# A change to a kernel

A Trainium2 kernel in Tile for eight cores. Each change is traced through the code before it is run; then its result is given, and at the end why.

## The inputs

From the reference program:

~~~python
D_MODEL = 1024
BATCH = 1
SEQ = 1024
DEPTH = 1
CHUNK = 64
N_MEM = 256
EPS = 1e-6
ROPE_THETA = 10000.0
NEG = -1e30
A_HEADS = 4
A_DK = 64
A_DV = 2 * A_DK
A_QK_W = A_HEADS * 2 * A_DK
A_WIDTH = A_HEADS * A_DV
Q_BLOCK = 128
B_HEADS = 8
B_DH = 64
B_WIDTH = B_HEADS * B_DH
B_LEFT_CHUNKS = 8
B_MAX_REL = 256
X_HEADS = 4
X_DH = D_MODEL // X_HEADS
D_FF = -(-(8 * D_MODEL) // (3 * 256)) * 256
OFF_QA = 0
OFF_KA = OFF_QA + A_QK_W
OFF_VA = OFF_KA + A_QK_W
OFF_QB = OFF_VA + A_WIDTH
OFF_KB = OFF_QB + B_WIDTH
OFF_VB = OFF_KB + B_WIDTH
OFF_GA = OFF_VB + B_WIDTH
OFF_GB = OFF_GA + D_MODEL
IN_COLS = OFF_GB + D_MODEL
kernel_name = "hybrid_diffattn_chunkband_memxattn_swiglu"
_drawn_inputs = setup_float32
def setup_float32(seed: int = 0) -> dict:
    key = jax.random.key(0)
    ks = jax.random.split(key, 24)
    nrm = lambda k, shape, sc: jax.random.normal(k, shape, jnp.float32) * sc
    gain = lambda k, shape: 1.0 + 0.05 * jax.random.normal(k, shape, jnp.float32)
    L = DEPTH
    return {
        "x": nrm(ks[0], (BATCH, SEQ, D_MODEL), 1.0),
        "mem": nrm(ks[1], (BATCH, N_MEM, D_MODEL), 1.0),
        "norm_mix_g": gain(ks[2], (L, D_MODEL)),
        "w_in": nrm(ks[3], (L, D_MODEL, IN_COLS), D_MODEL ** -0.5),
        "lam_q1": nrm(ks[4], (L, A_DK), 0.1),
        "lam_k1": nrm(ks[5], (L, A_DK), 0.1),
        "lam_q2": nrm(ks[6], (L, A_DK), 0.1),
        "lam_k2": nrm(ks[7], (L, A_DK), 0.1),
        "subln_g": gain(ks[8], (L, A_DV)),
        "rel_bias": nrm(ks[9], (L, B_HEADS, 2 * B_MAX_REL + 1), 0.1),
        "w_up_a": nrm(ks[10], (L, A_WIDTH, D_MODEL), A_WIDTH ** -0.5),
        "w_up_b": nrm(ks[11], (L, B_WIDTH, D_MODEL), B_WIDTH ** -0.5),
        "w_out": nrm(ks[12], (L, D_MODEL, D_MODEL), D_MODEL ** -0.5),
        "norm_cross_g": gain(ks[13], (L, D_MODEL)),
        "norm_mem_g": gain(ks[14], (L, D_MODEL)),
        "w_cq": nrm(ks[15], (L, D_MODEL, D_MODEL), D_MODEL ** -0.5),
        "w_ckv": nrm(ks[16], (L, D_MODEL, 2 * D_MODEL), D_MODEL ** -0.5),
        "w_co": nrm(ks[17], (L, D_MODEL, D_MODEL), D_MODEL ** -0.5),
        "norm_ffn_g": gain(ks[18], (L, D_MODEL)),
        "w_gate_up": nrm(ks[19], (L, D_MODEL, 2 * D_FF), D_MODEL ** -0.5),
        "w_down": nrm(ks[20], (L, D_FF, D_MODEL), D_FF ** -0.5),
        "norm_final_g": gain(ks[21], (D_MODEL,)),
    }
def setup_float32(seed=0):
    import zlib
    import numpy as np
    out = dict(_drawn_inputs(seed))
    spreads = {}
    factors = {'lam_k1': 4.019,
     'lam_q2': 4.261,
     'rel_bias': 8.0,
     'norm_cross_g': 8.0,
     'norm_mem_g': 7.287,
     'norm_ffn_g': 8.0}
    for name, (base, spread) in spreads.items():
        noise = np.random.default_rng([zlib.crc32(name.encode()), seed]).standard_normal(out[name].shape)
        drawn = base * np.exp(spread * noise) if base else spread * noise
        out[name] = __import__('jax').numpy.asarray(drawn.astype(out[name].dtype))
    for name, factor in factors.items():
        out[name] = (out[name] * factor).astype(out[name].dtype)
    return out
def setup_inputs():
    return {k: jnp.asarray(v).astype(jnp.bfloat16) for k, v in setup_float32(0).items()}
~~~

## The kernel

This version passes the check below. Parts that the changes do not touch are left out, as marked.

~~~python
import numpy as np
import ml_dtypes
from concourse import mybir, bass
from concourse.libnrt import PhysicalAddress, logical_to_physical_core_id, get_dma_mask_from_physical
I32 = mybir.dt.int32
BF = mybir.dt.bfloat16
H = mybir.dt.float16
FR = mybir.dt.float32r
F32 = mybir.dt.float32
ACTF = mybir.ActivationFunctionType
ALU = mybir.AluOpType
AX = mybir.AxisListType
EPS = 1e-6
LAM_INIT = 0.8 - 0.6
def input_shard_spec():
    rows = (None, ("core_a", "core_b", "hbm"), None)
    return {"rel_bias": rows, "x": rows, "w_down": (None, None, "hbm"), "norm_final_g": ("hbm",)}
def _route(arm, src, dst):
    base = arm.logical - arm.logical % 8
    ps, pd = (logical_to_physical_core_id(base + r, 0) for r in (src, dst))
    pa = PhysicalAddress.from_phys(pd, node_id=arm.pa.node_id)
    return pa.rid, pa.pnc, get_dma_mask_from_physical(ps, pd)
# ... lines 23 to 28 left out
    lo = (np.arange(1024) % 128) < 64
# ... lines 30 to 40 left out
def kernel(tc, ins, outs):
    nc = tc.nc
    G8 = [list(range(8))]
# ... lines 44 to 49 left out
    def kp(w, n0=None, n1=None):
        a = w[0].rearrange("(k p) n -> p k n", p=128)
        return a if n0 is None else a[:, :, n0:n1]
    P = tc.tile_pool(name="P", bufs=1)
    pp = P.__enter__()
    PS = tc.tile_pool(name="PS", bufs=1, space=bass.MemoryType.PSUM)
    ps = PS.__enter__()
    def big():
        return ps.tile([128, 1024], F32, tag="big", bufs=3, name="big")
    def sm():
        return ps.tile([128, 512], F32, tag="sm", bufs=2, name="sm")
    def pst(dt):
        return ps.tile([128, 1024], dt, tag="sm", bufs=2, name="pst")
    def wtile(name, dt=BF):
        return pp.tile([128, 8, 1024], dt, tag="W", bufs=8, name=name)
# ... lines 65 to 70 left out
    CH = [(i * 512, min(512, 2816 - i * 512)) for i in range(6)]
    W_gu = {}
    Gr = pp.tile([128, 8, 256], H, name="Gr")
    yAr = pp.tile([128, 8, 128], H, name="yAr")
    yBr = pp.tile([128, 8, 64], H, name="yBr")
    KVr = pp.tile([128, 8, 512], H, name="KVr")
    cm = pp.tile([128, 256], BF, name="cm")
    ident, anti = cm[:, 0:128], cm[:, 128:256]
    id16 = pp.tile([128, 128], H, name="id16")
    id2 = pp.tile([128, 128], BF, name="id2")
    wz = pp.tile([128, 512], BF, name="wz")
    id2h = pp.tile([128, 128], H, name="id2h")
    zero = pp.tile([128, 128], H, name="zero")
    ones = pp.tile([128, 128], H, name="ones")
    onec = pp.tile([128, 1], BF, name="onec")
    gmx = pp.tile([8, 128], BF, name="gmx")
    grow = pp.tile([24, 128], BF, name="grow")
    gf = pp.tile([128, 4, 8], F32, name="gf")
    gb = pp.tile([128, 2, 8], BF, name="gb")
    xoT = pp.tile([128, 8, 128], BF, name="xoT")
    x1T = pp.tile([128, 8, 128], H, name="x1T")
    subg = pp.tile([128, 1], BF, name="subg")
    subf = pp.tile([128, 1], F32, name="subf")
    gfin = pp.tile([128, 512], BF, name="gfin")
    lamt = pp.tile([128, 4, 64], BF, name="lamt")
    lam = pp.tile([128, 8], F32, name="lam")
    EN = mybir.EngineType
    MS = tc.manual_schedule(engines={EN.PE, EN.Activation, EN.DVE, EN.SP, EN.Pool})
# ... lines 99 to 102 left out
    EP = tc.tile_pool(name="E", bufs=1)
    ep = EP.__enter__()
    tab = ep.tile([64, 2, 1024], H, name="tab")
    dgx = ep.tile([128, 128], H, name="dgx")
    x_own = ep.tile([128, 1024], BF, tag="xo", name="x_own")
    rs_own = ep.tile([128, 1], F32, name="rs_own")
    e1 = ep.tile([1, 384], BF, name="e1")
    e1h = ep.tile([1, 768], H, name="e1h")
    e1c = ep.tile([1, 1], F32, name="e1c")
    TB = ep.tile([128, 384], H, name="TB")
    QA = ep.tile([128, 1024], H, name="QA")
    KA = ep.tile([128, 1024], H, name="KA")
    QB = ep.tile([128, 1024], H, name="QB")
    KB = ep.tile([128, 1024], H, name="KB")
    NMA = ep.tile([128, 8, 65], H, name="NMA")
    NMB = ep.tile([128, 8], H, name="NMB")
    VV = ep.tile([128, 8, 193], H, name="VV")
    V_own = xall[:, 7, 512:1024].bitcast(H)
    yB_s = ep.tile([128, 8, 64], H, name="yB_s")
    mraw = xall[:, 0:2, :]
    mT = xall[:, 2:4, :].bitcast(H).rearrange("p a (b f) -> p (a b) f", f=256)
    DR = tc.tile_pool(name="DR", bufs=1, space=bass.MemoryType.DRAM)
    dr = DR.__enter__()
    extd = dr.tile([1, 768], H, name="extd")
    gated = dr.tile([8, 16], H, name="gated")
# ... lines 128 to 137 left out
    for i, off in enumerate([0, 1536, 512, 2048]):
        nc.sync.dma_start(out=Win[:, :, i * 64:(i + 1) * 64], in_=wi[:, :, bass.ds(pid * 64 + off, 64)])
    def load_w(W, n, ks=(0, 2, 4, 6)):
        for a in ks:
            b = a + (1 if len(ks) in (3, 5) else 2)
            nc.sync.dma_start(out=W[:, a:b, :], in_=kp(ins[n])[:, a:b, :])
    def load_gu(j, us=(0, 1), ks=(0, 4)):
        o, n = CH[j]
        if j not in W_gu:
            W_gu[j] = wtile(f"W_gu{j}").rearrange("p k (u n) -> p k u n", u=2)
        for u in us:
            for a in ks:
                b = a + (2 if ks == (0, 2) else 4)
                nc.sync.dma_start(out=W_gu[j][:, a:b, u, 0:n], in_=kp(ins["w_gate_up"], u * 2816 + o, u * 2816 + o + n)[:, a:b])
    gates = []
    def gate(ap):
        gates.append(1)
        nc.sync.dma_start(out=gated[len(gates):len(gates) + 1, :], in_=ap)
    epst = pp.tile([128, 2], F32, name="epst")
    ms0 = ep.tile([128, 8], F32, name="ms0")
    hs = ep.tile([128, 8, 128], H, tag="ys", name="hs")
# ... lines 159 to 164 left out
    def rsqrt_(y, m, eps, n=1):
        w = pool["s"].tile([128, 3, n], F32, tag="nw", bufs=3, name="nw")
# ... lines 167 to 170 left out
        for c in (3.0, 12.0):
# ... lines 172 to 177 left out
            nc.vector.scalar_tensor_tensor(dst, w[:, 2], c, w[:, 1], ALU.subtract, ALU.mult)
    def transp(src, dst, ev):
        p = pst(BF)
        for k in range(8):
            nc.tensor.transpose(p[:, k * 128:(k + 1) * 128], src[:, k * 128:(k + 1) * 128], ident)
        pr = p[:].rearrange("p (k f) -> p k f", k=8)
        if ev == "dve":
            nc.vector.tensor_copy(dst[:, :, :], pr)
        else:
            nc.scalar.copy(dst[:, :, :], pr)
    nc.scalar.activation(ms0[:, 7:8], epst[:, 1:2], ACTF.Sqrt)
    def v3(ap, k=4):
        return ap.rearrange("p (k f) -> p k f", k=k)
    def warm(n):
        p = big()
        for _ in range(n):
            nc.tensor.matmul(p[:, 0:512], wz[:, 0:128], wz[:], start=True, stop=True)
    KS = ((0, 2), (2, 5), (5, 8))
    def norm_T(src, dg, dst, gain, a, b):
        p = sm()
        for k in range(a, b):
            nc.tensor.matmul(p[:, (k - a) * 128:(k - a + 1) * 128], src[:, k * 128:k * 128 + 128], dg, start=True, stop=True)
        nc.vector.tensor_tensor(dst[:, a:b, :], v3(p[:, 0:(b - a) * 128], b - a), gain[:, a:b].unsqueeze(2).to_broadcast([128, b - a, 128]), ALU.mult)
# ... lines 201 to 213 left out
    for i, (a, b) in enumerate(KS):
        norm_T(x_own, dgx[:], hs, gf[:, 0], a, b)
        inc = cc.remote_dma_broadcast_einops(hT[:, :, a * 128:b * 128], hs[:, a:b, :].rearrange("p k f -> p (k f)"), remote_sem=cc.sems[4 + i], repeat="R p f -> S p R f")
        cc.wait_inc(cc.sems[4 + i], inc, acquire=[hT[:, :, a * 128:b * 128]])
    nc.vector.memset(QA[:], 0.0)
    nc.vector.memset(KA[:], 0.0)
# ... lines 220 to 226 left out
    for tile_, side, a, b, row in mask_rows:
# ... lines 228 to 246 left out
    nc.sync.dma_start(out=Win[:, :, 832:960], in_=wk[:, :, bass.ds(pid * 128 + 1024, 128)])
    for i, n in enumerate(["w_up_a", "w_up_b"]):
        for a in (0, 2):
            nc.sync.dma_start(out=W_ups[:, i * 4 + a:i * 4 + a + 2, :], in_=kp(ins[n])[:, a:a + 2, :])
    load_w(W_out, "w_out")
    load_w(W_cq, "w_cq")
    cosT, sinT = tab[:, 0], tab[:, 1]
    raw, pqk = {}, {}
    def proj(half, blk, ks):
        for k in ks:
            nc.tensor.matmul(pqk[half, blk], W_qk[:, k, blk * 128:(blk + 1) * 128], hv[:, half * 4:half * 4 + 4, k, :], start=(k == 0), stop=(k == 7))
    def rcopy(half, blk):
        raw[half, blk] = ep.tile([128, 512], H, tag="raw", bufs=3, name="raw")
        nc.scalar.copy(raw[half, blk][:], pqk[half, blk])
    def rope(half, blk):
        hs_ = slice(half * 512, half * 512 + 512)
        A, B = ((QA, QB), (KA, KB))[blk]
        p = raw[half, blk]
        r1 = ep.tile([64, 512], H, tag="r1", name="r1")
        r2 = ep.tile([64, 512], H, tag="r2", name="r2")
        nc.vector.tensor_tensor(r1[:], p[0:64, :], cosT[:, hs_], ALU.mult)
        nc.vector.tensor_tensor(r2[0:32, :], p[32:64, :], sinT[32:64, hs_], ALU.mult)
        nc.vector.tensor_tensor(r2[32:64, :], p[0:32, :], sinT[0:32, hs_], ALU.mult)
        nc.vector.tensor_tensor(A[0:64, hs_], r1[:], r2[:], ALU.add)
        nc.gpsimd.tensor_copy(B[64:128, hs_], p[64:128, :])
    blocks = [(0, 0), (0, 1), (1, 0), (1, 1)]
    warm(1)
    pgf = sm()
    nc.tensor.matmul(pgf[:, 0:24], grow[:], ident[0:24, 0:24], start=True, stop=True)
    nc.vector.tensor_copy(gf[:, 1:4].rearrange("p a k -> p (a k)"), pgf[:, 0:24])
    warm(1)
# ... lines 278 to 288 left out
    yA_s = ep.tile([128, 8, 128], H, tag="ys", name="yA_s")
    rsm = ep.tile([128, 2], F32, name="rsm")
    rsl = ep.tile([128, 2], F32, name="rsl")
    rsh = ep.tile([128, 2], H, name="rsh")
    rbm = ep.tile([128, 256], F32, name="rbm")
    dgm = ep.tile([128, 2, 2, 128], H, name="dgm")
    def mem_stats(t):
        nc.scalar.activation(xall[:, 5, :], mraw[:, t, :], ACTF.Square, scale=0.5, accum_out=ms0[:, t + 2:t + 3])
    def mem_rstd():
        nc.scalar.activation(rsl[:], ms0[:, 2:4], ACTF.Sqrt, scale=1.0 / 256, bias=epst[:, 0:1])
        nc.scalar.activation(ms0[:, 6:7], epst[:, 1:2], ACTF.Exp)
        nc.vector.reciprocal(rsm[:], rsl[:])
        nc.gpsimd.tensor_copy(rsh[:], rsm[:])
        nc.gpsimd.tensor_tensor(rsl[:], rsm[:], rsh[:], ALU.subtract)
        for t in range(2):
            nc.gpsimd.tensor_scalar(dgm[:, 0, t], id16[:], rsm[:, t:t + 1], None, ALU.mult)
            nc.gpsimd.tensor_scalar(dgm[:, 1, t], id16[:], rsl[:, t:t + 1], None, ALU.mult)
    nc.gpsimd.memset(zero[:], 0.0)
    nc.gpsimd.tensor_scalar(id2h[:], ident, 2.0, None, ALU.mult)
    nc.gpsimd.tensor_scalar(id2[:], ident, 2.0, None, ALU.mult)
    nc.gpsimd.tensor_scalar(gb[:, 0], gf[:, 2, :], 0.5, None, ALU.mult)
    nc.gpsimd.tensor_copy(gb[:, 1], gf[:, 3, :])
    PTA = [ep.tile([128, 1024 - 128 * kt], H, name=f"PTA{kt}") for kt in range(8)]
    def pieces(lo, hi, step=512):
        c = lo
        while c < hi:
            n = min(hi, (c // step + 1) * step)
            yield c, n
            c = n
    def max_A(t):
        w = (t + 1) * 128
        p = big()
        for a, b in pieces(0, w):
            nc.tensor.matmul(p[:, a:b], QA[:, t * 128:(t + 1) * 128], KA[:, a:b], start=True, stop=True)
        nc.vector.tensor_reduce(NMA[:, t, 64:65], p[:, 0:w], AX.X, ALU.max, negate=True)
    def max_B(t):
        k0 = max(0, t - 4)
        w = (t + 1 - k0) * 128
        p = big()
        for a, b in pieces(0, w):
            nc.tensor.matmul(p[:, a:b], QB[:, t * 128:(t + 1) * 128], KB[:, k0 * 128 + a:k0 * 128 + b], start=True, stop=False)
        for kt in range(max(0, t - 2), t + 1):
            d = t - kt
            o = (kt - k0) * 128
            nc.tensor.matmul(p[:, o:o + 128], TB[:, d * 128:(d + 1) * 128], anti, start=False, stop=(o + 128 == w or (o + 128) % 512 == 0))
        nc.vector.tensor_reduce(NMB[:, t:t + 1], p[:, 0:w], AX.X, ALU.max, negate=True)
    def v_proj(t):
        p = sm()
        for i in range(2):
            for k in range(8):
                nc.tensor.matmul(p[:, i * 128:i * 128 + 128], hv[:, t + i, k, :], W_vv[:, k, :], start=(k == 0), stop=(k == 7))
        pv_ = p[:, 0:256].rearrange("p (t f) -> p t f", t=2)
        nc.scalar.copy(v3(V_own, 8)[:, t:t + 2, :], pv_[:, :, 0:64])
        nc.scalar.copy(VV[:, t:t + 2, 129:193], pv_[:, :, 64:128])
    def v_swap():
        for arm in tc.SwitchCoreId([EN.Pool], n=128):
            me = arm.logical % 8
            rid, pnc, mask = _route(arm, me, me ^ 1)
            cc.remote_dma_fused([bass.RemoteDMATransfer(srcs=[bass.Src(V_own)], dsts=[bass.Dst(V_par, rid=rid, pnc=pnc, write_sem=cc.sems[7].sem)], dma_engine_mask=mask)])
        nc.gpsimd.tensor_copy(VV[:, :, 64:128], v3(V_own, 8))
    def v_take():
        cc.wait_inc(cc.sems[7], 16, acquire=[V_par])
        nc.gpsimd.tensor_copy(VV[:, :, 0:64], v3(V_par, 8))
    def aug_A(hq):
        p = sm()
        for i in range(4):
            t = hq * 4 + i
            nc.tensor.matmul(p[0:65, i * 128:(i + 1) * 128], NMA[:, t, :], ident, start=True, stop=True)
        nc.scalar.copy(QA[64:65, hq * 512:(hq + 1) * 512], p[64:65, :])
    def aug_B(hq):
        p = big() if hq else sm()
        for i in range(4):
            t = hq * 4 + i
            nc.tensor.matmul(p[0:1, i * 128:(i + 1) * 128], NMB[:, t:t + 1], ident, start=True, stop=True)
        nc.scalar.copy(QB[0:1, hq * 512:(hq + 1) * 512], p[0:1, 0:512])
    def mem_T(t, a):
        p = pst(BF)
        for k in range(4):
            c = (a * 4 + k) * 128
            nc.tensor.transpose(p[:, k * 128:(k + 1) * 128], mraw[:, t, c:c + 128], ident)
        nc.vector.tensor_tensor(mT[:, a * 4:a * 4 + 4, t * 128:(t + 1) * 128], v3(p[:, 0:512]), gf[:, 1, a * 4:a * 4 + 4].unsqueeze(2).to_broadcast([128, 4, 128]), ALU.mult)
    def mem_rb():
        p = sm()
        for i in range(2):
            nc.tensor.matmul(p[:, 0:256], ones[:], dgm[:, i], start=(i == 0), stop=(i == 1))
        nc.scalar.copy(rbm[:], p[:, 0:256])
    def mem_k():
        p = big()
        for k in range(8):
            nc.tensor.matmul(p[:, 0:256], W_kv[:, k, 0:128], mT[:, k, :], start=(k == 0), stop=(k == 7))
        return p
    def mem_v():
        p2 = big()
        for t in range(2):
            for k in range(8):
                nc.tensor.matmul(p2[:, t * 128:(t + 1) * 128], mT[:, k, t * 128:(t + 1) * 128], W_kv[:, k, 128:256], start=(k == 0), stop=(k == 7))
        return p2
    def mem_kv_ev(p, p2):
        KV_s = ep.tile([128, 512], H, tag="xo", name="KV_s")
        for t in range(2):
            nc.scalar.activation(KV_s[:, 256 + t * 128:384 + t * 128], p2[:, t * 128:(t + 1) * 128], ACTF.Copy, scale=rsm[:, t:t + 1])
        nc.vector.tensor_tensor(KV_s[:, 0:256], p[:, 0:256], rbm[:], ALU.mult)
        inc = cc.remote_dma_broadcast_einops(KVr[:], KV_s[:], remote_sem=cc.sems[3], repeat="R p f -> S p R f")
        cc.wait_inc(cc.sems[3], inc, acquire=[KVr[:]])
    v_proj(0)
    v_proj(2)
# ... lines 395 to 404 left out
    PTB = []
    def PTB_tiles():
        lo = ep.tile([128, 3, 640], H, name="PTB_lo")
        PTB.extend(lo[:, kt, :] for kt in range(3))
        PTB.extend(ep.tile([128, 128 * (min(kt + 4, 7) - kt + 1)], H, name=f"PTB{kt}") for kt in range(3, 8))
        G.append(ep.tile([128, 8, 256], H, name="G_s"))
    G = []
    def st_A(kt):
        w = 1024 - kt * 128
        p = big()
        for a, b in pieces(0, w):
            nc.tensor.matmul(p[:, a:b], KA[:, kt * 128:(kt + 1) * 128], QA[:, kt * 128 + a:kt * 128 + b], start=True, stop=True)
        nc.scalar.activation(PTA[kt][:, :], p[:, 0:w], ACTF.Exp, scale=0.125)
    def st_B(kt):
        w = 128 * (min(kt + 4, 7) - kt + 1)
        p = big()
        for a, b in pieces(0, w):
            nc.tensor.matmul(p[:, a:b], KB[:, kt * 128:(kt + 1) * 128], QB[:, kt * 128 + a:kt * 128 + b], start=True, stop=(a != 0))
        m = min(w, 384)
        nc.tensor.matmul(p[:, 0:m], anti, TB[:, 0:m], start=False, stop=True)
        nc.scalar.activation(PTB[kt][:, :], p[:, 0:w], ACTF.Exp, scale=0.125)
    def g_mm(ab, hh, p=None, ks=range(8)):
        p = p or sm()
        for k in ks:
            nc.tensor.matmul(p[:, 0:512], W_g[:, k, ab * 128:ab * 128 + 128], hv[:, hh * 4:hh * 4 + 4, k, :], start=(k == 0), stop=(k == 7))
        return p, ab, hh
    def g_ev(p, ab, hh):
        nc.scalar.activation(G[0][:, hh * 4:hh * 4 + 4, ab * 128:(ab + 1) * 128], v3(p[:, 0:512]), ACTF.Tanh, scale=0.5)
    rs = ep.tile([128, 16], F32, name="rs")
    def pv(ts, PT, y, lag, w, vo, lo):
        p = sm()
        v = p[:, 0:len(ts) * w].rearrange("p (t f) -> p t f", f=w)
        for i, t in enumerate(ts):
            k0 = max(0, t - lag)
            for kt in range(k0, t + 1):
                o = (t - kt) * 128
                nc.tensor.matmul(v[:, i, :], PT[kt][:, o:o + 128], VV[:, kt, vo:vo + w], start=(kt == k0), stop=(kt == t))
            yield
        n = len(ts)
        r = rs[:, ts[0] + (8 if lo else 0):ts[0] + n + (8 if lo else 0)]
        nc.vector.reciprocal(r, v[:, :, lo:lo + 1].rearrange("p t o -> p (t o)"))
        d = w - 1
        src = v[:, :, 0:d] if lo else v[:, :, 1:w]
        nc.vector.tensor_tensor(y[:, ts[0]:ts[0] + n, :], src, r.unsqueeze(2).to_broadcast([128, n, d]), ALU.mult)
        yield
    def pv_A(ts):
        return pv(ts, PTA, yA_s, 8, 129, 0, 128)
    def pv_B(ts):
        return pv(ts, PTB, yB_s, 4, 65, 128, 0)
    def run(g):
        for _ in g:
            pass
# ... lines 457 to 471 left out
    def lambda_(i):
        l2 = xall[:, 7, 0:256].bitcast(F32).rearrange("p (a f) -> p a f", a=2)
        if i == 0:
            nc.vector.tensor_tensor(l2[:, 0], lamt[:, 0], lamt[:, 1], ALU.mult)
            nc.vector.tensor_tensor(l2[:, 1], lamt[:, 2], lamt[:, 3], ALU.mult)
            nc.vector.tensor_reduce(lam[:, 0:2], l2, AX.X, ALU.add)
        elif i == 1:
            nc.scalar.activation(lam[:, 2:4], lam[:, 0:2], ACTF.Exp)
        else:
            nc.vector.tensor_tensor(lam[:, 4:5], lam[:, 3:4], lam[:, 2:3], ALU.subtract)
            nc.vector.tensor_scalar(lam[:, 5:6], lam[:, 4:5], -LAM_INIT, None, ALU.add)
            nc.vector.tensor_scalar(subf[:], subg[:], 1.0 - LAM_INIT, None, ALU.mult)
    for kt in range(8):
# ... lines 485 to 500 left out
        if kt == 5:
            g_ev(*g0)
            inc = cc.remote_dma_broadcast_einops(Gr[:], G[0][:], remote_sem=cc.sems[0], rearrange="R p S f -> S p R f")
            cc.wait_inc(cc.sems[0], inc, acquire=[Gr[:]])
            gate(G[0][0:1, 7, 240:256])
            load_w(W_co, "w_co", (0, 1, 2))
# ... lines 507 to 512 left out
    run(pv_A([6, 7]))
    inc = cc.remote_dma_broadcast_einops(yAr[:], yA_s[:], remote_sem=cc.sems[1], rearrange="R p S f -> S p R f")
    cc.wait_inc(cc.sems[1], inc, acquire=[yAr[:]])
    gate(yA_s[0:1, 7, 0:16])
    load_w(W_co, "w_co", (3, 4, 5, 6, 7))
# ... lines 518 to 528 left out
    wtmp = ep.tile([128, 12], F32, name="wtmp")
    yv = yAr[:].rearrange("p (h c) f -> p h c f", c=2)
    st_B(4)
    for a in (0, 64):
        nc.vector.scalar_tensor_tensor(o32[:, :, a:a + 64], yv[:, :, 1, a:a + 64], lam[:, 5:6], yv[:, :, 0, 64 - a:128 - a], ALU.mult, ALU.add)
    for h in range(4):
        nc.vector.scalar_tensor_tensor(osq[:, h], o32[:, h], 2.0, o32[:, h], ALU.mult, ALU.mult, accum_out=wtmp[:, 4 + h:5 + h])
    next(pb0)
    st_B(5)
# ... lines 538 to 543 left out
    pgn = big()
    nc.tensor.matmul(pgn[:, 0:512], ones[0:1, :], gfin[0:1, :], start=True, stop=True)
    next(pb1)
    rsqrt_(wtmp[:, 8:12], wtmp[:, 4:8], EPS, 4)
    for h in range(4):
        nc.vector.tensor_scalar(dgo[:, h], id16[:], wtmp[:, 8 + h:9 + h], None, ALU.mult)
    nc.scalar.copy(gfin[:], pgn[:, 0:512])
    run(pb0)
    run(pb1)
    inc = cc.remote_dma_broadcast_einops(yBr[:], yB_s[:], remote_sem=cc.sems[2], rearrange="R p S f -> S p R f")
    cc.wait_inc(cc.sems[2], inc, acquire=[yBr[:]])
    gate(yB_s[0:1, 7, 0:16])
    load_gu(0, (0,), (4,))
    load_gu(0, (1,))
    load_gu(1)
    def up_mm(s_, p, cs):
        for i, c in enumerate(cs):
            for k in range(4):
                nc.tensor.matmul(p[:, i * 128:(i + 1) * 128], W_ups[:, s_ * 4 + k, c * 128:(c + 1) * 128], yT[:, s_ * 4 + k, :], start=(k == 0), stop=(k == 3))
    kp1 = mem_k()
    pto = big()
    for h in range(4):
        nc.tensor.matmul(pto[:, h * 128:(h + 1) * 128], o32[:, h, :], dgo[:, h], start=True, stop=True)
    kp2 = mem_v()
    yT = pp.tile([128, 8, 128], H, name="yT")
    nc.scalar.activation(yT[:, 0:4, :], v3(pto[:, 0:512]), ACTF.Copy, scale=subf[:])
    pu0 = sm()
    up_mm(0, pu0, range(0, 4))
# ... lines 572 to 578 left out
    PS = tc.tile_pool(name="PT", bufs=1, space=bass.MemoryType.PSUM, reuse_waits="tile")
    ps = PS.__enter__()
    def bank(dt=F32):
        return ps.tile([128, 512 if dt == F32 else 1024], dt, tag="bank", bufs=6, name="bank")
    def rbank():
        return ps.tile([128, 512], F32, tag="res", bufs=2, name="rbank")
    LP = tc.tile_pool(name="L", bufs=1, reuse_waits="tile")
    lp = LP.__enter__()
    pool["s"] = lp
    W_dn, dn_w = [], []
    wd = ins["w_down"][0].rearrange("(k p) n -> p k n", p=128)
    def load_dn():
        a = len(W_dn)
        b = min(a + 16, 22)
        w = wtile("W_dn")[:].rearrange("p k (t n) -> p (k t) n", t=2)
        dn_w.append(w)
        W_dn.extend(w[:, i, :] for i in range(b - a))
        for c in range(a, b, 4):
            d = min(c + 4, b)
            nc.sync.dma_start(out=w[:, c - a:d - a, :], in_=wd[:, c:d, :])
    mgT = lp.tile([128, 8, 128], H, tag="s4", name="mgT")
    m1 = lp.tile([128, 8, 128], H, tag="s5", name="m1")
    m2 = lp.tile([128, 8, 128], H, tag="s6", name="m2")
    Gc = Gr[:].rearrange("p r (a f) -> p (r a) f", a=2)
    def up_ev(s_, p, cs):
        n = len(cs)
        sl = slice(cs[0], cs[0] + n)
        mo = (m1, m2)[s_]
        nc.vector.scalar_tensor_tensor(mo[:, sl], Gc[:, s_ * 8 + cs[0]:s_ * 8 + cs[0] + n], 1.0, v3(p[:, 0:n * 128], n), ALU.add, ALU.mult)
        if s_ == 1:
            nc.vector.tensor_tensor(mgT[:, sl], m1[:, sl], m2[:, sl], ALU.add)
    def up(s_, p, cs):
        up_mm(s_, p, cs)
        up_ev(s_, p, cs)
    up_ev(0, pu0, range(0, 4))
    up(0, bank(), range(4, 6))
    ybf = yBr[:].rearrange("p r f -> p (r f)")
    for a in (0, 2):
        pt = bank(H)
        for h in range(2):
            nc.tensor.transpose(pt[:, h * 128:(h + 1) * 128], ybf[:, (a + h) * 128:(a + h + 1) * 128], id16[:])
        (nc.vector.tensor_copy if a else nc.scalar.copy)(yT[:, 4 + a:6 + a, :], v3(pt[:, 0:256], 2))
    up(0, bank(), range(6, 8))
    up(1, bank(), range(0, 4))
    up(1, bank(), range(4, 6))
    up(1, bank(), range(6, 8))
    load_gu(4)
    st = lp.tile([128, 16], F32, name="st")
    def resid0(idm, baseT, hh):
        p = rbank()[:]
        nc.tensor.matmul(p, idm, baseT[:, hh * 4:hh * 4 + 4, :], start=True, stop=False)
        return p
    def resid1(p, W, actT, hh, ks):
        for c in range(4):
            for k in ks:
                cb = hh * 4 + c
                nc.tensor.matmul(p[:, c * 128:(c + 1) * 128], W[:, k, cb * 128:(cb + 1) * 128], actT[:, k, :], start=False, stop=(k == 7 and c == 3))
    def after(ps_, gain, cps, xg, sq, xT):
        lo, hi = slice(0, 4), slice(4, 8)
        for p, sl in zip(ps_, (lo, hi)):
            nc.vector.tensor_tensor(xg[:, sl], v3(p), gain[:, sl].unsqueeze(2).to_broadcast([128, 4, 128]), ALU.mult)
            if sl is lo:
                nc.scalar.activation(xT[:, lo], v3(p), ACTF.Copy, scale=cps)
        nc.scalar.activation(sq[:, hi], v3(ps_[1]), ACTF.Square, scale=cps)
        nc.vector.tensor_tensor(sq[:, lo], xT[:, lo], xT[:, lo], ALU.mult)
        return lambda: nc.scalar.activation(xT[:, hi], v3(ps_[1]), ACTF.Copy, scale=cps)
    def stats(sq, y, p=None):
        p = p or bank()
        for k in range(8):
            nc.tensor.matmul(p[:, 0:1], sq[:, k, :], onec[:], start=(k == 0), stop=(k == 7))
        rsqrt_(y, p[:, 0:1], EPS)
    xg = lp.tile([128, 8, 128], H, tag="s7", name="xg")
    sq = lp.tile([128, 8, 128], BF, tag="s8", name="sq")
    pr = [resid0(id2[:], xoT, hh) for hh in range(2)]
    for hh, ks in ((0, range(0, 4)), (1, range(0, 4)), (0, range(4, 8)), (1, range(4, 8))):
        resid1(pr[hh], W_out, mgT, hh, ks)
    late = after(pr, gb[:, 0], 0.5, xg, sq, x1T)
    load_gu(5)
    qT = lp.tile([128, 8, 128], H, tag="s3", name="qT")
    pc = lp.tile([128, 4, 256], H, tag="s0", name="pc")
    pT = lp.tile([128, 8, 128], H, tag="s1", name="pT")
    oT = lp.tile([128, 8, 128], H, tag="s5", name="oT")
    cmx = lp.tile([128, 4, 4], F32, name="cmx")
    dgh = lp.tile([128, 8, 128], H, tag="s6", name="dgh")
    rc = st[:, 0:1]
    def cq(ps_, h, ks):
        for c in range(2):
            for k in ks:
                nc.tensor.matmul(ps_[c], W_cq[:, k, (h * 2 + c) * 128:(h * 2 + c + 1) * 128], xg[:, k, :], start=(k == 0), stop=(k == 7))
    def qcopy(p, h, c=0, n=2):
        nc.scalar.activation(qT[:, h * 2 + c:h * 2 + c + n, :], v3(p, n), ACTF.Copy, scale=1.0 / 16)
    def halves():
        p = bank()
        return p[:, 0:256], (p[:, 0:128], p[:, 128:256])
    def score(h):
        s = bank()
        for c2 in range(2):
            nc.tensor.matmul(s[:, 0:256], qT[:, h * 2 + c2, :], KVr[:, h * 2 + c2, 0:256], start=(c2 == 0), stop=(c2 == 1))
        return s
    def smax(h, s):
        mx, mb, ls, rl = (cmx[:, h, i:i + 1] for i in range(4))
        nc.vector.tensor_reduce(mx, s[:, 0:256], AX.X, ALU.max, negate=True)
        nc.vector.tensor_scalar(mb, mx, rc, None, ALU.mult)
        nc.scalar.activation(pc[:, h, :], s[:, 0:256], ACTF.Exp, bias=mb, scale=rc, accum_out=ls)
    def sdiag(h):
        nc.vector.reciprocal(cmx[:, h, 3:4], cmx[:, h, 2:3])
        nc.vector.tensor_scalar(dgh[:, h, :], id16[:], cmx[:, h, 3:4], None, ALU.mult)
    def att_T(h):
        pt = bank()
        for m in range(2):
            nc.tensor.matmul(pt[:, m * 128:m * 128 + 128], pc[:, h, m * 128:(m + 1) * 128], dgh[:, h, :], start=True, stop=True)
        nc.scalar.copy(pT[:, h * 2:h * 2 + 2, :], v3(pt[:, 0:256], 2))
    def att_V(h):
        po = bank()
        for c2 in range(2):
            o = c2 * 128
            for m in range(2):
                nc.tensor.matmul(po[:, o:o + 128], KVr[:, h * 2 + c2, 256 + m * 128:384 + m * 128], pT[:, h * 2 + m, :], start=(m == 0), stop=(m == 1))
        nc.vector.tensor_copy(oT[:, h * 2:h * 2 + 2, :], v3(po[:, 0:256], 2))
    qp = [[bank()[:, 0:128] for _ in range(2)] for _ in range(2)]
    for ks in (range(0, 4), range(4, 8)):
        for h in range(2):
            cq(qp[h], h, ks)
            if ks[0]:
                for c in range(2):
                    qcopy(qp[h][c], h, c, 1)
                if h == 0:
                    stats(sq, rc)
    late()
    s0 = score(0)
    q2, q2h = halves()
    cq(q2h, 2, range(8))
    qcopy(q2, 2)
    s1 = score(1)
    smax(0, s0)
    smax(1, s1)
    q3, q3h = halves()
    cq(q3h, 3, range(8))
    sdiag(0)
    s2 = score(2)
    qcopy(q3, 3)
    att_T(0)
    sdiag(1)
    pr = [resid0(id16[:], x1T, 0)]
    att_T(1)
    smax(2, s2)
    s3 = score(3)
    att_V(0)
    smax(3, s3)
    pr.append(resid0(id16[:], x1T, 1))
    att_V(1)
    sdiag(2)
    resid1(pr[0], W_co, oT, 0, [0, 1])
    resid1(pr[1], W_co, oT, 1, [0, 1])
    att_T(2)
    sdiag(3)
    resid1(pr[0], W_co, oT, 0, [2, 3])
    att_V(2)
    att_T(3)
    resid1(pr[1], W_co, oT, 1, [2, 3])
    att_V(3)
    load_dn()
    x2T = lp.tile([128, 8, 128], H, name="x2T")
    xf = lp.tile([128, 8, 128], H, tag="s4", name="xf")
    sq2 = lp.tile([128, 8, 128], BF, tag="s8", name="sq2")
    resid1(pr[0], W_co, oT, 0, [4, 5])
    resid1(pr[0], W_co, oT, 0, [6, 7])
    resid1(pr[1], W_co, oT, 1, range(4, 8))
    after(pr, gb[:, 1], 1.0, xf, sq2, x2T)()
    load_dn()
    aT = lp.tile([128, 22, 128], BF, name="aT")
    rbf = lp.tile([128, 128], F32, name="rbf")
    dgf = lp.tile([128, 128], H, name="dgf")
    every = lp.tile([128, 2, 4, 1024], BF, name="every")
    rs_ev = lp.tile([128, 2, 4, 2], F32, name="rs_ev")
    x2P = dn_w[1][:, 6:8, :].bitcast(H).rearrange("p t (c f) -> p t c f", c=4)
    KB_ = ((0, 8), (8, 16), (16, 20), (20, 22))
    aP = [dn_w[1][:, 8 + i * 4:12 + i * 4, :].rearrange("p (t k) (c f) -> p t (k c) f", t=2, c=4) for i in range(2)]
    aP += [lp.tile([128, 2, b - a, 128], BF, name=f"aP{a}")[:] for a, b in KB_[2:]]
    C2 = tc.collective(replica_groups=G8, shared_outs=[every[:], rs_ev[:], x2P] + aP, sems=7)
    c2 = C2.__enter__()
    c2.wait_entry_barrier(synchronizes=[every[:], rs_ev[:], x2P] + aP)
    def pair_send(a, b):
        i = [n for n, (lo, hi) in enumerate(KB_) if lo <= a and b <= hi][0]
        for arm in tc.SwitchCoreId([EN.Pool], n=128):
            me = arm.logical % 8
            q = me % 2
            rid, pnc, mask = _route(arm, me, me ^ 1)
            def send(src, dst):
                c2.remote_dma_fused([bass.RemoteDMATransfer(srcs=[bass.Src(src)], dsts=[bass.Dst(dst, rid=rid, pnc=pnc, write_sem=c2.sems[i].sem)], dma_engine_mask=mask)])
            dst = aP[i][:, q, a - KB_[i][0]:b - KB_[i][0], :]
            send(aT[:, a:b, :], dst)
            nc.gpsimd.tensor_copy(dst, aT[:, a:b, :])
            if a == 0:
                send(x2T[:, 4 - 4 * q:8 - 4 * q, :], x2P[:, q])
                nc.gpsimd.tensor_copy(x2P[:, q], x2T[:, 4 * q:4 * q + 4, :])
    for j in range(6):
        o, n = CH[j]
        nb = n // 128
        def gu_mm(p, u, cb, ks):
            for k in ks:
                nc.tensor.matmul(p, W_gu[j][:, k, u, cb * 128:(cb + 1) * 128], xf[:, k, :], start=(k == 0), stop=(k == 7))
        pg = [bank() for _ in range(4)] if j == 0 else [bank()]
        if j == 0:
            for ks in (range(0, 4), range(4, 8)):
                for cb in range(4):
                    gu_mm(pg[cb][:, 0:128], 0, cb, ks)
            stats(sq2, st[:, 2:3], rbank())
            nc.vector.tensor_scalar(dgf[:], id16[:], st[:, 2:3], None, ALU.mult)
        else:
            for cb in range(nb):
                gu_mm(pg[0][:, cb * 128:(cb + 1) * 128], 0, cb, range(8))
        pu = bank()
        for cb in range(nb):
            gu_mm(pu[:, cb * 128:(cb + 1) * 128], 1, cb, range(8))
        if j == 0:
            pb_ = rbank()
            nc.tensor.matmul(pb_[:, 0:128], ones[:], dgf[:], start=True, stop=True)
            nc.scalar.copy(rbf[:], pb_[:, 0:128])
        pu = v3(pu[:, 0:n], nb)
        rbb = rbf[:].unsqueeze(1).to_broadcast([128, nb, 128])
        gs = lp.tile([128, 4, 128], H, tag="gs", bufs=2, name="gs")
        ur = lp.tile([128, 4, 128], BF, tag="ur", bufs=2, name="ur")
        th = lp.tile([128, 4, 128], H, tag="th", bufs=2, name="th")
        sg = lp.tile([128, 4, 128], BF, tag="sg", bufs=2, name="sg")
        if j == 0:
            for cb in range(4):
                nc.vector.tensor_tensor(gs[:, cb], pg[cb][:, 0:128], rbf[:], ALU.mult)
        else:
            nc.vector.tensor_tensor(gs[:, 0:nb], v3(pg[0][:, 0:n], nb), rbb, ALU.mult)
        nc.scalar.activation(th[:, 0:nb], gs[:, 0:nb], ACTF.Tanh, scale=0.5)
        nc.vector.tensor_tensor(ur[:, 0:nb], pu, rbb, ALU.mult)
        nc.vector.scalar_tensor_tensor(sg[:, 0:nb], th[:, 0:nb], 1.0, gs[:, 0:nb], ALU.add, ALU.mult)
        nc.vector.tensor_tensor(aT[:, j * 4:j * 4 + nb], sg[:, 0:nb], ur[:, 0:nb], ALU.mult)
        if j != 0 and j != 2:
            pair_send(*KB_[j - 2 if j > 2 else j // 2])
    nc.scalar.activation(st[:, 8:9], epst[:, 1:2], ACTF.Sqrt)
    ms3 = lp.tile([128, 8], F32, name="ms3")
    jk = lp.tile([128, 512], BF, tag="s3", name="jk")
    sx = lp.tile([128, 2, 512], BF, name="sx")
    vq = lp.tile([128, 2], F32, name="vq")
    rq = lp.tile([128, 3, 2, 4], F32, name="rq")
    orow = out[0].rearrange("(r t p) f -> p t r f", t=2, p=128)
    def down(t, cuts):
        for lo, hi in zip(cuts, cuts[1:]):
            n = hi - lo
            p = bank()
            for i, (a, b) in enumerate(KB_):
                if t == 0 and lo == 0:
                    c2.wait_inc(c2.sems[i], (32, 16, 16, 16)[i], acquire=[aP[i]] + ([x2P] if i == 0 else []))
                for k in range(a, b):
                    nc.tensor.matmul(p[:, 0:n], aP[i][:, t, k - a, :], W_dn[k][:, lo:hi], start=(k == 0), stop=(k == 21))
                    if k == 8:
                        for c in range(n // 128):
                            nc.tensor.matmul(p[:, c * 128:(c + 1) * 128], x2P[:, t, lo // 128 + c, :], id2h[:], start=False, stop=False)
            m = ms3[:, t * 4 + lo // 256:t * 4 + lo // 256 + 1]
            nc.scalar.activation(jk[:, 0:n], p[:, 0:n], ACTF.Square, scale=1.0 / 64, accum_out=m)
            if lo == 0:
                nc.vector.tensor_scalar(vq[:, t:t + 1], m, 4.0, 2 * EPS, ALU.mult, ALU.add)
            else:
                nc.vector.scalar_tensor_tensor(vq[:, t:t + 1], m, 4.0, vq[:, t:t + 1], ALU.mult, ALU.add)
            nc.vector.tensor_tensor(sx[:, t, lo:hi], p[:, 0:n], gfin[:, lo:hi], ALU.mult)
    def collect(t, cuts):
        for arm in tc.SwitchCoreId([EN.Pool, EN.SP, EN.DVE, EN.Activation], n=128):
            me = arm.logical % 8
            r, q = me // 2, me % 2
            if me:
                rid, pnc, mask = _route(arm, me, 0)
                sem = c2.sems[4 if t == 0 else 5 if r == 0 else 6]
                def to0(src, dst):
                    c2.remote_dma_fused([bass.RemoteDMATransfer(srcs=[bass.Src(src)], dsts=[bass.Dst(dst, rid=rid, pnc=pnc, write_sem=sem.sem)], dma_engine_mask=mask)])
                for a, b in zip(cuts, cuts[1:]):
                    to0(sx[:, t, a:b], every[:, t, r, q * 512 + a:q * 512 + b])
                to0(vq[:, t:t + 1], rs_ev[:, t, r, q:q + 1])
                continue
            eng = {k: bin(_route(arm, k, 0)[2]).count("1") for k in range(1, 8)}
            for sem, lo, hi in (((4, 0, 4),) if t == 0 else ((5, 0, 1), (6, 1, 4))):
                srcs = [k for k in eng if lo <= k // 2 < hi]
                c2.wait_inc(c2.sems[sem], len(cuts) * sum(eng[k] for k in srcs), acquire=[every[:, t, lo:hi], rs_ev[:, t, lo:hi]])
                if lo == 0:
                    nc.vector.tensor_copy(rs_ev[:, t, 0, 0:1], vq[:, t:t + 1])
                u, v, w = (rq[:, i, t, lo:hi] for i in range(3))
                nc.vector.tensor_tensor(u, rs_ev[:, t, lo:hi, 0], rs_ev[:, t, lo:hi, 1], ALU.add)
                nc.scalar.activation(v, u, ACTF.Sqrt)
                nc.vector.reciprocal(w, v)
                for k in range(lo, hi):
                    row, rstd = every[:, t, k, :], rq[:, 2, t, k:k + 1]
                    if k == 0:
                        nc.vector.tensor_scalar(row[:, 0:512], sx[:, t, :], rstd, None, ALU.mult)
                        nc.vector.tensor_scalar(row[:, 512:1024], row[:, 512:1024], rstd, None, ALU.mult)
                    else:
                        nc.vector.tensor_scalar(row, row, rstd, None, ALU.mult)
                    nc.sync.dma_start(out=orow[:, t, k, :], in_=row)
    down(0, (0, 512))
    collect(0, (0, 512))
    down(1, (0, 384))
    down(1, (384, 512))
    collect(1, (0, 384, 512))
    C2.__exit__(None, None, None)
    MS.__exit__(None, None, None)
    LP.__exit__(None, None, None)
    PS.__exit__(None, None, None)
    P.__exit__(None, None, None)
~~~

## The check

Each version is built for the chip and then run in the instruction-level simulator with its race detector on. The run must end, and the outputs must be finite and agree with the reference within bounds. A version can fail by a data race, a semaphore race, a deadlock, NaN or inf, wrong values, a read of memory that it has not written, or a refusal by the build. The simulator fills memory that was never written with NaN and refuses most reads of bytes that still belong to an earlier tile. Tile gives a tile its slot at its first write; tiles of one tag take their slots in the order in which the code first writes them, while other ready work may be reordered; a deadlock over slots is found when the kernel is built.

## Change 1, to the kernel above

~~~diff
--- before.py
+++ after.py
@@ -749,15 +749,14 @@
     aT = lp.tile([128, 22, 128], BF, name="aT")
     rbf = lp.tile([128, 128], F32, name="rbf")
     dgf = lp.tile([128, 128], H, name="dgf")
-    every = lp.tile([128, 2, 4, 1024], BF, name="every")
-    rs_ev = lp.tile([128, 2, 4, 2], F32, name="rs_ev")
+    every = lp.tile([128, 2, 4, 2, 257], F32, name="every")
     x2P = dn_w[1][:, 6:8, :].bitcast(H).rearrange("p t (c f) -> p t c f", c=4)
     KB_ = ((0, 8), (8, 16), (16, 20), (20, 22))
     aP = [dn_w[1][:, 8 + i * 4:12 + i * 4, :].rearrange("p (t k) (c f) -> p t (k c) f", t=2, c=4) for i in range(2)]
     aP += [lp.tile([128, 2, b - a, 128], BF, name=f"aP{a}")[:] for a, b in KB_[2:]]
-    C2 = tc.collective(replica_groups=G8, shared_outs=[every[:], rs_ev[:], x2P] + aP, sems=7)
+    C2 = tc.collective(replica_groups=G8, shared_outs=[every[:], x2P] + aP, sems=7)
     c2 = C2.__enter__()
-    c2.wait_entry_barrier(synchronizes=[every[:], rs_ev[:], x2P] + aP)
+    c2.wait_entry_barrier(synchronizes=[every[:], x2P] + aP)
     def pair_send(a, b):
         i = [n for n, (lo, hi) in enumerate(KB_) if lo <= a and b <= hi][0]
         for arm in tc.SwitchCoreId([EN.Pool], n=128):
@@ -815,29 +814,28 @@
     nc.scalar.activation(st[:, 8:9], epst[:, 1:2], ACTF.Sqrt)
     ms3 = lp.tile([128, 8], F32, name="ms3")
     jk = lp.tile([128, 512], BF, tag="s3", name="jk")
-    sx = lp.tile([128, 2, 512], BF, name="sx")
-    vq = lp.tile([128, 2], F32, name="vq")
-    rq = lp.tile([128, 3, 2, 4], F32, name="rq")
+    sxv = lp.tile([128, 2, 257], F32, name="sx")
+    sx = sxv[:, :, 0:256].bitcast(BF)
+    vq = [sxv[:, t, 256:257] for t in range(2)]
+    rq = lp.tile([128, 3, 2, 4, 1], F32, name="rq")
     orow = out[0].rearrange("(r t p) f -> p t r f", t=2, p=128)
-    def down(t, cuts):
-        for lo, hi in zip(cuts, cuts[1:]):
-            n = hi - lo
-            p = bank()
-            for i, (a, b) in enumerate(KB_):
-                if t == 0 and lo == 0:
-                    c2.wait_inc(c2.sems[i], (32, 16, 16, 16)[i], acquire=[aP[i]] + ([x2P] if i == 0 else []))
-                for k in range(a, b):
-                    nc.tensor.matmul(p[:, 0:n], aP[i][:, t, k - a, :], W_dn[k][:, lo:hi], start=(k == 0), stop=(k == 21))
-                    if k == 8:
-                        for c in range(n // 128):
-                            nc.tensor.matmul(p[:, c * 128:(c + 1) * 128], x2P[:, t, lo // 128 + c, :], id2h[:], start=False, stop=False)
-            m = ms3[:, t * 4 + lo // 256:t * 4 + lo // 256 + 1]
-            nc.scalar.activation(jk[:, 0:n], p[:, 0:n], ACTF.Square, scale=1.0 / 64, accum_out=m)
-            if lo == 0:
-                nc.vector.tensor_scalar(vq[:, t:t + 1], m, 4.0, 2 * EPS, ALU.mult, ALU.add)
-            else:
-                nc.vector.scalar_tensor_tensor(vq[:, t:t + 1], m, 4.0, vq[:, t:t + 1], ALU.mult, ALU.add)
-            nc.vector.tensor_tensor(sx[:, t, lo:hi], p[:, 0:n], gfin[:, lo:hi], ALU.mult)
+    def down_mm(p, t, lo, hi, ks):
+        n = hi - lo
+        for k in ks:
+            i = [a <= k < b for a, b in KB_].index(True)
+            nc.tensor.matmul(p[:, 0:n], aP[i][:, t, k - KB_[i][0], :], W_dn[k][:, lo:hi], start=(k == 0), stop=(k == 21))
+            if k == 7:
+                for c in range(n // 128):
+                    nc.tensor.matmul(p[:, c * 128:(c + 1) * 128], x2P[:, t, lo // 128 + c, :], id2h[:], start=False, stop=False)
+    def down_ev(p, t, lo, hi):
+        n = hi - lo
+        m = ms3[:, t * 4 + lo // 256:t * 4 + lo // 256 + 1]
+        nc.scalar.activation(jk[:, 0:n], p[:, 0:n], ACTF.Square, scale=1.0 / 64, accum_out=m)
+        if lo == 0:
+            nc.vector.tensor_scalar(vq[t], m, 4.0, 2 * EPS, ALU.mult, ALU.add)
+        else:
+            nc.vector.scalar_tensor_tensor(vq[t], m, 4.0, vq[t], ALU.mult, ALU.add)
+        nc.vector.tensor_tensor(sx[:, t, lo:hi], p[:, 0:n], gfin[:, lo:hi], ALU.mult)
     def collect(t, cuts):
         for arm in tc.SwitchCoreId([EN.Pool, EN.SP, EN.DVE, EN.Activation], n=128):
             me = arm.logical % 8
@@ -846,34 +844,42 @@
                 rid, pnc, mask = _route(arm, me, 0)
                 sem = c2.sems[4 if t == 0 else 5 if r == 0 else 6]
                 def to0(src, dst):
-                    c2.remote_dma_fused([bass.RemoteDMATransfer(srcs=[bass.Src(src)], dsts=[bass.Dst(dst, rid=rid, pnc=pnc, write_sem=sem.sem)], dma_engine_mask=mask)])
-                for a, b in zip(cuts, cuts[1:]):
-                    to0(sx[:, t, a:b], every[:, t, r, q * 512 + a:q * 512 + b])
-                to0(vq[:, t:t + 1], rs_ev[:, t, r, q:q + 1])
+                    return bass.RemoteDMATransfer(srcs=[bass.Src(src)], dsts=[bass.Dst(dst, rid=rid, pnc=pnc, write_sem=sem.sem)], dma_engine_mask=mask)
+                moves = [to0(sxv[:, t, a:b], every[:, t, r, q, a:b]) for a, b in zip(cuts, cuts[1:])]
+                for m in moves:
+                    c2.remote_dma_fused([m])
                 continue
             eng = {k: bin(_route(arm, k, 0)[2]).count("1") for k in range(1, 8)}
             for sem, lo, hi in (((4, 0, 4),) if t == 0 else ((5, 0, 1), (6, 1, 4))):
                 srcs = [k for k in eng if lo <= k // 2 < hi]
-                c2.wait_inc(c2.sems[sem], len(cuts) * sum(eng[k] for k in srcs), acquire=[every[:, t, lo:hi], rs_ev[:, t, lo:hi]])
+                c2.wait_inc(c2.sems[sem], (len(cuts) - 1) * sum(eng[k] for k in srcs), acquire=[every[:, t, lo:hi]])
                 if lo == 0:
-                    nc.vector.tensor_copy(rs_ev[:, t, 0, 0:1], vq[:, t:t + 1])
+                    nc.vector.tensor_copy(every[:, t, 0, 0, 256:257], vq[t])
                 u, v, w = (rq[:, i, t, lo:hi] for i in range(3))
-                nc.vector.tensor_tensor(u, rs_ev[:, t, lo:hi, 0], rs_ev[:, t, lo:hi, 1], ALU.add)
+                nc.vector.tensor_tensor(u, every[:, t, lo:hi, 0, 256:257], every[:, t, lo:hi, 1, 256:257], ALU.add)
                 nc.scalar.activation(v, u, ACTF.Sqrt)
                 nc.vector.reciprocal(w, v)
                 for k in range(lo, hi):
-                    row, rstd = every[:, t, k, :], rq[:, 2, t, k:k + 1]
+                    row, rstd = every[:, t, k, :, 0:256].bitcast(BF), rq[:, 2, t, k, :]
                     if k == 0:
-                        nc.vector.tensor_scalar(row[:, 0:512], sx[:, t, :], rstd, None, ALU.mult)
-                        nc.vector.tensor_scalar(row[:, 512:1024], row[:, 512:1024], rstd, None, ALU.mult)
+                        nc.vector.tensor_scalar(row[:, 0, :], sx[:, t, 0:512], rstd, None, ALU.mult)
+                        nc.vector.tensor_scalar(row[:, 1, :], row[:, 1, :], rstd, None, ALU.mult)
                     else:
                         nc.vector.tensor_scalar(row, row, rstd, None, ALU.mult)
-                    nc.sync.dma_start(out=orow[:, t, k, :], in_=row)
-    down(0, (0, 512))
-    collect(0, (0, 512))
-    down(1, (0, 384))
-    down(1, (384, 512))
-    collect(1, (0, 384, 512))
+                    nc.sync.dma_start(out=orow[:, t, k, :].rearrange("p (q f) -> p q f", q=2), in_=row)
+    for i in range(4):
+        c2.wait_inc(c2.sems[i], (32, 16, 16, 16)[i], acquire=[aP[i]] + ([x2P] if i == 0 else []))
+    pd = [bank() for _ in range(3)]
+    down_mm(pd[0], 0, 0, 512, range(0, 8))
+    down_mm(pd[1], 1, 0, 384, range(0, 7))
+    down_mm(pd[0], 0, 0, 512, range(8, 22))
+    down_ev(pd[0], 0, 0, 512)
+    collect(0, (0, 257))
+    down_mm(pd[1], 1, 0, 384, range(7, 22))
+    down_ev(pd[1], 1, 0, 384)
+    down_mm(pd[2], 1, 384, 512, range(0, 22))
+    down_ev(pd[2], 1, 384, 512)
+    collect(1, (0, 192, 257))
     C2.__exit__(None, None, None)
     MS.__exit__(None, None, None)
     LP.__exit__(None, None, None)
~~~

### Trace

1. The hunks in order.
   - `every` becomes F32 `[128, 2, 4, 2, 257]` and `rs_ev` goes. `shared_outs` and the entry barrier lose `rs_ev`.
   - `sx` and `vq` become views of `sxv` `[128, 2, 257]` F32. `rq` gains a trailing 1.
   - `down` splits into `down_mm` and `down_ev`. The `x2P` matmuls move from k == 8 to k == 7.
   - In `collect` a core sends rows and statistic together, and the wait factor becomes `len(cuts) - 1`. Core 0 reads statistics at column 256, and rows through a bfloat16 bitcast.
   - The tail hoists the four `c2.wait_inc` lines, takes three banks and interleaves `down_mm` calls.

2. Space. The old `every` is 2·4·1024·2 = 16384 bytes and `rs_ev` is 64, so 16448. The new `every` is 2·4·2·257·4 = 16448. The old `sx` plus `vq` is 2048 + 8 = 2056, and `sxv` is 2·257·4 = 2056. `rq` stays at 24 floats. There is no growth beyond padding.

3. Views. `sxv[:, :, 0:256].bitcast(BF)` is `[128, 2, 512]` with a t step of 514 elements. Its last dimension stays contiguous, and the start for t = 1 is byte 1028, a multiple of 4. `vq[t]` sits at byte t·1028 + 1024, also aligned for float32. The Trainium skill's SBUF page requires a start at a multiple of the element size, and both views meet it. Row k of `every` is `[128, 2, 512]` with step 514; partitions come from dim 0 alone.

4. Does every byte sent have a writer? For t = 0, `down_ev(pd[0], 0, 0, 512)` writes bf16 0:512 (floats 0:256) and `vq[0]` (float 256). The single move is `sxv[:, 0, 0:257]`, fully written. For t = 1, bf16 0:384 is floats 0:192 and bf16 384:512 is floats 192:256; `vq[1]` is set when lo == 0 and updated in place when lo == 384. The moves are 0:192 and 192:257, both issued after both `down_ev` calls. The second carries the final statistic. All bytes are written. Reading bf16 pairs as float32 in a DMA does no arithmetic, and equal dtypes on both sides mean no cast.

5. Semaphore counts. For t = 0, cuts (0, 257) give one move, and the wait is 1·sum of engines. Before, there was one row move plus one `vq` move, so the factor was 2 = len(cuts). For t = 1, cuts (0, 192, 257) give two moves and a factor of 2; before it was 3 = len(cuts). Each move raises the semaphore by the engines in its mask, as the unchanged `eng` popcount assumes. Core 1 (r = 0) uses `sems[5]`, cores 2 to 7 `sems[6]`; core 0 waits with srcs {1} and {2..7}. The two moves share a semaphore, and the skill's DMA page warns that partial counts say nothing of either. Here the wait is for the whole total, so it cannot pass early.

6. Destinations. `every[:, t, r, q, a:b]` is a different range for each core, t and cut. Core 0 has no remote writer for `[t, 0, 0]`. It writes float 256 there with `tensor_copy(every[:, t, 0, 0, 256:257], vq[t])`, and floats 0:256 through `row[:, 0, :]` from `sx`, both after the acquire of `every[:, t, lo:hi]`. Could a remote write for t = 1, rows 1 to 3, collide with core 0's local work before `sems[6]`? In the `sems[5]` pass the local accesses stay within `every[:, 1, 0]`, whose span ends before row 1. There is no overlap.

7. Shapes on core 0. `u` is `rq[:, 0, t, lo:hi]`, `[128, n, 1]`; both inputs are `[128, n, 1]`. `rstd` is `rq[:, 2, t, k, :]`, `[128, 1]` float32, legal as a pointer scalar. `row[:, 0, :]` and `sx[:, t, 0:512]` are both `[128, 512]`. The whole-row multiply uses the same view as source and destination, so two-port halves do not cross. The store pairs `[128, 2, 512]` with `orow[:, t, k, :]` rearranged to q = 2: column q·512 + f matches the old q·512 offset.

8. `down_mm`. For k = 0, i = 0, `aP[0][:, t, 0]` starts the bank. k = 7 gives index 7, then the `x2P` matmuls with start False. k = 8 gives i = 1 and index 0. k = 16 gives i = 2, index 0; k = 21 gives i = 3, index 1, stop True. For pd[0], ranges 0..7 and 8..21 cover 22 terms with x2P once. For pd[1], 0..6 and 7..21 do the same, with c = 0, 1, 2 over columns 0:384. For pd[2], the one chunk is `x2P[:, t, 3]`, landing at p[:, 0:128]. No term is lost or doubled.

9. Does interleaving break an accumulation? `first_mm` clears one bank over the quadrants written. pd[0], pd[1] and pd[2] are separate tiles of tag `bank`, each a full 2 KiB bank, so pd[0] cannot clear pd[1]'s bits. The pd[1] group stays open over `collect(0)`, but that switch names Pool, SP, DVE and Activation, not PE, and none of its lines touch pd[1]. The first writes come in the order 0, 1, 2. Three live tiles fit six slots, and the gate/up banks are read out without depending on them. No slot cycle forms.

10. The hoisted waits. Can waiting for all four blocks stop a peer? Every `pair_send` stands earlier: j = 1, 3, 4, 5 send blocks 0 to 3, and each `aT` block depends only on local gate/up work. Block 0 sends two moves against 32, the rest one against 16, as before. Both sides send before waiting, whichever queue carries the wait. The acquires list all of `aP` and `x2P` before the first read at k = 0 or k = 7, including pd[1], which formerly came later.

11. Evacuation. `down_ev` reads its bank after stop: pd[0] after k = 21, pd[1] after its second call, pd[2] after its only one. `ms3` columns are 0, 4 and 4 + 384//256 = 5, distinct. `jk` is scratch rewritten on one engine. `vq[1]` in place on VectorE depends on its own earlier write, which Tile tracks. Writes to `sxv[:, 1]` while the t = 0 send reads `sxv[:, 0]` are in disjoint bytes.

12. Weighing. The omitted `_consts` and `rsqrt_` lines do not bear on these hunks. The riskiest new access is core 0's read of statistics at `every[..., 256:257]`, delivered with the rows; `(len(cuts) - 1) * sum(eng[k] for k in srcs)` with its acquire closes it. A smaller risk is the builder's handling of a group open across the switch. No fault was found; a pass is forecast.

Verdict before the run: it passes the check (chance of passing: 88 in 100).

### Result

The version passed the check.

## Why change 1 passed

A near version produced NaN or inf:

~~~text
concourse.bass_interp.WorkerFailure: Worker process crashed during simulation: 6 (exit code 1), 7 (exit code 1), 8 (exit code 1)
Worker 6 raised bass_rust.NonfiniteError: sx_3204 has 1 nan elements, 0.006009615384615385%
(The other workers' errors are in this exception's `raised`, and on stderr.)
~~~

From that version to this one (the hunks that bear on the fault; one other is left out):

~~~diff
--- before.py
+++ after.py
@@ -750,5 +750,5 @@
     rbf = lp.tile([128, 128], F32, name="rbf")
     dgf = lp.tile([128, 128], H, name="dgf")
-    every = lp.tile([128, 2, 4, 2, 514], BF, name="every")
+    every = lp.tile([128, 2, 4, 2, 257], F32, name="every")
     x2P = dn_w[1][:, 6:8, :].bitcast(H).rearrange("p t (c f) -> p t c f", c=4)
     KB_ = ((0, 8), (8, 16), (16, 20), (20, 22))
@@ -815,6 +815,7 @@
     ms3 = lp.tile([128, 8], F32, name="ms3")
     jk = lp.tile([128, 512], BF, tag="s3", name="jk")
-    sx = lp.tile([128, 2, 514], BF, name="sx")
-    vq = [sx[:, t, 512:514].bitcast(F32) for t in range(2)]
+    sxv = lp.tile([128, 2, 257], F32, name="sx")
+    sx = sxv[:, :, 0:256].bitcast(BF)
+    vq = [sxv[:, t, 256:257] for t in range(2)]
     rq = lp.tile([128, 3, 2, 4, 1], F32, name="rq")
     orow = out[0].rearrange("(r t p) f -> p t r f", t=2, p=128)
@@ -845,5 +846,5 @@
                 def to0(src, dst):
                     return bass.RemoteDMATransfer(srcs=[bass.Src(src)], dsts=[bass.Dst(dst, rid=rid, pnc=pnc, write_sem=sem.sem)], dma_engine_mask=mask)
-                moves = [to0(sx[:, t, a:b], every[:, t, r, q, a:b]) for a, b in zip(cuts, cuts[1:])]
+                moves = [to0(sxv[:, t, a:b], every[:, t, r, q, a:b]) for a, b in zip(cuts, cuts[1:])]
                 for m in moves:
                     c2.remote_dma_fused([m])
@@ -874,10 +875,10 @@
     down_mm(pd[0], 0, 0, 512, range(8, 22))
     down_ev(pd[0], 0, 0, 512)
-    collect(0, (0, 514))
+    collect(0, (0, 257))
     down_mm(pd[1], 1, 0, 384, range(7, 22))
     down_ev(pd[1], 1, 0, 384)
     down_mm(pd[2], 1, 384, 512, range(0, 22))
     down_ev(pd[2], 1, 384, 512)
-    collect(1, (0, 384, 514))
+    collect(1, (0, 192, 257))
     C2.__exit__(None, None, None)
     MS.__exit__(None, None, None)
~~~

The riskiest place is the operand type of the send that carries rows and statistic together. The near version kept `sx` as `[128, 2, 514]` bfloat16 and sent `sx[:, t, a:b]`, with the float32 `vq[t]` lying over elements 512:514. The message counts one NaN at 0.006009615384615385%, which is 1 in 16640 = 128 × 130. Of the `sx` views printed, only the move 384:514 of `collect(1, (0, 384, 514))` has 130 columns, so the operand is that one. Its last two bfloat16 elements per partition are the halves of a float32. The low half is mantissa bits, which can spell a bfloat16 NaN.

This version sends `sxv[:, t, a:b]` from a float32 tile into a float32 `every`, cut at 192 and 257. The statistic is then read as the finite float32 it is. A pair of bfloat16 values read as float32 takes its exponent from the upper value, so it is finite whenever that value is. The views `sx` and `vq` keep the computing types.

The deciding rule comes from the message: the simulator tests a tile's elements for finiteness in the type in which they are read. The Trainium skill ties a DMA cast to differing dtypes, and here both sides agree, so the near version's copy would likely have moved the bytes unchanged on a chip (not run).

The trace in hindsight. The forecast was right. Step 4 came nearest: every sent byte has a writer, and the move is "no cast". It stopped short of asking whether each element is finite in the type the send reads, which is where the near version failed; step 12 put the greatest risk on core 0's statistics read instead. Recounted: 16448 and 2056 bytes, move factors 1 and 2, 22 terms per bank, `ms3` columns 0, 4 and 5. The result settles step 12's doubt over a group open across the switch. `rsqrt_` and `_consts` did not bear on it.

To carry over. When values of two widths are packed in one tile for a single send, check that each element is finite in the type the send reads: bfloat16 pairs viewed as float32 stay finite if the upper value is, while the low half of a float32 viewed as bfloat16 may be a NaN.
